# A change to a kernel

A Trainium2 kernel in Tile for eight cores. Each change is traced through the code before it is run; then its result is given, and at the end why.

## The reference

~~~python
import jax, jax.numpy as jnp
from jax import lax
import numpy as np
D_MODEL = 2048
BATCH = 1
SEQ = 1024
DEPTH = 1
CHUNK = 64
MIX_WIDTH = D_MODEL
ATT_WIDTH = MIX_WIDTH // 2
HG_WIDTH = MIX_WIDTH - ATT_WIDTH
ATT_HEAD_DIM = 128
ATT_HEADS = ATT_WIDTH // ATT_HEAD_DIM
ATT_LEFT_CHUNKS = 8
ATT_BAND = ATT_LEFT_CHUNKS + 1
MAX_REL = 128
HG_EXPAND = 128
HG_HEADS = HG_WIDTH // HG_EXPAND
HG_KDIM = HG_EXPAND
HG_FDIM = HG_HEADS * HG_KDIM
HG_VDIM = HG_WIDTH // HG_HEADS
IN_SPLITS = (ATT_WIDTH, ATT_WIDTH, ATT_WIDTH, ATT_WIDTH, HG_FDIM, HG_FDIM, HG_WIDTH, HG_WIDTH)
IN_COLS = sum(IN_SPLITS)
EPS = 1e-6
kernel_name = "hymba_chunkattn_hgrn2_adaln_block"
def _rms(x, g):
    xf = x.astype(jnp.float32)
    y = xf * lax.rsqrt(jnp.mean(xf * xf, axis=-1, keepdims=True) + EPS)
    return (y * g.astype(jnp.float32)).astype(x.dtype)
def _chunk_attention(q, k, v, q_g, k_g, rel_bias):
    B, T, H, dh = q.shape
    N = T // CHUNK
    q = _rms(q, q_g).reshape(B, N, CHUNK, H, dh)
    k = _rms(k, k_g).reshape(B, N, CHUNK, H, dh)
    v = v.reshape(B, N, CHUNK, H, dh)
    pad = ((0, 0), (ATT_LEFT_CHUNKS, 0), (0, 0), (0, 0), (0, 0))
    kp = jnp.pad(k, pad)
    vp = jnp.pad(v, pad)
    band_idx = jnp.arange(N)[:, None] + jnp.arange(ATT_BAND)[None, :]
    kb = kp[:, band_idx].reshape(B, N, ATT_BAND * CHUNK, H, dh)
    vb = vp[:, band_idx].reshape(B, N, ATT_BAND * CHUNK, H, dh)
    scores = jnp.einsum('bnqhd,bnkhd->bnhqk', q, kb).astype(jnp.float32) * (dh ** -0.5)
    qi = jnp.arange(CHUNK)
    kj = jnp.arange(ATT_BAND * CHUNK)
    dist = ATT_LEFT_CHUNKS * CHUNK + qi[:, None] - kj[None, :]
    bias_idx = jnp.clip(dist, -MAX_REL, MAX_REL) + MAX_REL
    bias = rel_bias.astype(jnp.float32)[:, bias_idx]
    valid = (jnp.arange(N)[:, None] + kj[None, :] // CHUNK) >= ATT_LEFT_CHUNKS
    scores = jnp.where(valid[None, :, None, None, :], scores + bias[None, None], -jnp.inf)
    p = jax.nn.softmax(scores, axis=-1).astype(v.dtype)
    out = jnp.einsum('bnhqk,bnkhd->bnqhd', p, vb)
    return out.reshape(B, T, H * dh)
def _hgrn2(q_raw, f_raw, i, lb, o_g):
    B, T, _ = q_raw.shape
    N = T // CHUNK
    out_dtype = i.dtype
    f32 = jnp.float32
    q = jax.nn.silu(q_raw.astype(f32))
    fr = f_raw.astype(f32)
    lb = lb.astype(f32)
    logf = jnp.log(lb + (1.0 - lb) * jax.nn.sigmoid(fr))
    k = (1.0 - lb) * jax.nn.sigmoid(-fr)
    v = i.astype(f32)
    def to_chunks(a, d):
        return a.reshape(B, N, CHUNK, HG_HEADS, d).transpose(1, 0, 3, 2, 4)
    qc, kc, lc = to_chunks(q, HG_KDIM), to_chunks(k, HG_KDIM), to_chunks(logf, HG_KDIM)
    vc = to_chunks(v, HG_VDIM)
    tril = jnp.arange(CHUNK)[:, None] >= jnp.arange(CHUNK)[None, :]
    def step(S, xs):
        qn, kn, vn, ln = xs
        b = jnp.cumsum(ln, axis=2)
        b_last = b[:, :, -1]
        inter = jnp.einsum('bhcd,bhde->bhce', qn * jnp.exp(b), S)
        diff = b[:, :, :, None, :] - b[:, :, None, :, :]
        decay = jnp.exp(jnp.where(tril[None, None, :, :, None], diff, -jnp.inf))
        A = jnp.einsum('bhtd,bhtsd,bhsd->bhts', qn, decay, kn)
        intra = jnp.einsum('bhts,bhse->bhte', A, vn)
        k_dec = kn * jnp.exp(b_last[:, :, None, :] - b)
        S_new = jnp.exp(b_last)[..., None] * S + jnp.einsum('bhsd,bhse->bhde', k_dec, vn)
        return S_new, inter + intra
    S0 = jnp.zeros((B, HG_HEADS, HG_KDIM, HG_VDIM), f32)
    _, o = lax.scan(step, S0, (qc, kc, vc, lc))
    o = o.transpose(1, 0, 3, 2, 4).reshape(B, T, HG_HEADS, HG_VDIM)
    o = _rms(o, o_g)
    return o.reshape(B, T, HG_WIDTH).astype(out_dtype)
def setup_float32(seed: int = 0) -> dict:
    key = jax.random.key(0)
    ks = jax.random.split(key, 16)
    D = D_MODEL
    f32 = jnp.float32
    nrm = lambda k, s: jax.random.normal(k, s, f32)
    return {
        "x": nrm(ks[0], (BATCH, SEQ, D)),
        "c": nrm(ks[1], (BATCH, D)),
        "norm_g": 1.0 + 0.1 * nrm(ks[2], (DEPTH, D)),
        "w_ada": nrm(ks[3], (DEPTH, D, 3 * D)) * D ** -0.5,
        "b_ada": 0.01 * nrm(ks[4], (DEPTH, 3 * D)),
        "w_in": nrm(ks[5], (DEPTH, D, IN_COLS)) * D ** -0.5,
        "q_norm_g": 1.0 + 0.1 * nrm(ks[6], (DEPTH, ATT_HEAD_DIM)),
        "k_norm_g": 1.0 + 0.1 * nrm(ks[7], (DEPTH, ATT_HEAD_DIM)),
        "rel_bias": 0.5 * nrm(ks[8], (DEPTH, ATT_HEADS, 2 * MAX_REL + 1)),
        "lower_bounds": nrm(ks[9], (DEPTH + 1, HG_FDIM)),
        "hg_norm_g": 1.0 + 0.1 * nrm(ks[10], (DEPTH, HG_VDIM)),
        "w_out": nrm(ks[11], (DEPTH, MIX_WIDTH, D)) * MIX_WIDTH ** -0.5,
    }
def reference_float32(x, c, norm_g, w_ada, b_ada, w_in, q_norm_g, k_norm_g, rel_bias,
              lower_bounds, hg_norm_g, w_out):
    B, T, D = x.shape
    lbs = jnp.cumsum(jax.nn.softmax(lower_bounds.astype(jnp.float32), axis=0), axis=0)
    offsets = np.cumsum(IN_SPLITS)[:-1].tolist()
    c_act = jax.nn.silu(c)
    for l in range(DEPTH):
        mod = c_act @ w_ada[l] + b_ada[l]
        shift, scale, gate = jnp.split(mod, 3, axis=-1)
        h = _rms(x, norm_g[l]) * (1.0 + scale[:, None, :]) + shift[:, None, :]
        proj = h @ w_in[l]
        a_q, a_k, a_v, a_z, g_q, g_f, g_i, g_z = jnp.split(proj, offsets, axis=-1)
        hs = (B, T, ATT_HEADS, ATT_HEAD_DIM)
        att = _chunk_attention(a_q.reshape(hs), a_k.reshape(hs), a_v.reshape(hs),
                               q_norm_g[l], k_norm_g[l], rel_bias[l])
        att = att * jax.nn.silu(a_z)
        hg = _hgrn2(g_q, g_f, g_i, lbs[l], hg_norm_g[l]) * jax.nn.silu(g_z)
        y = jnp.concatenate([att, hg], axis=-1) @ w_out[l]
        x = x + gate[:, None, :] * y
    return x
_drawn_inputs = setup_float32
def setup_float32(seed=0):
    import zlib
    import numpy as np
    out = dict(_drawn_inputs(seed))
    spreads = {}
    factors = {'b_ada': 5.985, 'q_norm_g': 8.0, 'k_norm_g': 8.0, 'rel_bias': 3.522, 'lower_bounds': 2.916}
    for name, (base, spread) in spreads.items():
        noise = np.random.default_rng([zlib.crc32(name.encode()), seed]).standard_normal(out[name].shape)
        drawn = base * np.exp(spread * noise) if base else spread * noise
        out[name] = __import__('jax').numpy.asarray(drawn.astype(out[name].dtype))
    for name, factor in factors.items():
        out[name] = (out[name] * factor).astype(out[name].dtype)
    return out
def setup_inputs():
    return {k: jnp.asarray(v).astype(jnp.bfloat16) for k, v in setup_float32(0).items()}
def reference(**inputs):
    out = reference_float32(**{k: v.astype(jnp.float32) for k, v in inputs.items()})
    return jax.tree.map(lambda v: v.astype(jnp.bfloat16), out)
~~~

## The kernel

This version passes the check below.

~~~python
import numpy as np
from concourse import bass, mybir
from concourse.libnrt import PhysicalAddress, get_dma_mask_from_physical, logical_to_physical_core_id
AF = mybir.ActivationFunctionType
ALU = mybir.AluOpType
BF = mybir.dt.bfloat16
F32 = mybir.dt.float32
U8 = mybir.dt.uint8
ALLC = ("core_a", "core_b", "hbm")
EPS = 1e-6
NEG = -1.0e30
PIECES = (1, 1, 2, 2, 2, 2, 2, 2, 2)
SA = 12
KS = 14
HT = 512
WARM0, WARM1, WARM = 6, 8, 1
OUT_GROUPS = ((0, 2), (2, 1), (3, 1), (4, 1), (5, 1), (6, 1), (7, 1))
def input_shard_spec():
    return {"rel_bias": (None, ALLC, None), "lower_bounds": (None, ALLC), "w_ada": (None, ALLC, None), "c": (None, ALLC)}
def _level_masks():
    m = np.zeros((128, 5, 2 * HT // 4), np.uint8)
    s = np.arange(128)[:, None]
    for l in range(5):
        h = 1 << l
        t = np.array([c for c in range(128) if (c // h) % 2 == 1])[None, :]
        ok = (s // (2 * h) == t // (2 * h)) & ((s // h) % 2 == 0)
        m[:, l] = np.tile(ok.astype(np.uint8), (1, 4))
    return m.reshape(128, 5 * 256)
def kernel(tc, ins, outs):
    import ml_dtypes
    nc = tc.nc
    out = outs[0]
    x = ins["x"][0]
    w_in = ins["w_in"][0]
    w_ada = ins["w_ada"][0]
    w_out = ins["w_out"][0]
    groups = [list(range(8))]
    SYNC = mybir.DependencyInfo(mybir.DependencyClass.Sync, mybir.DependencyReason.DATA)
    mask_dram = nc.inline_tensor(_level_masks(), name="lvl_masks")
    ident_dram = nc.inline_tensor(np.eye(128).astype(ml_dtypes.bfloat16), name="ident_c")
    fscr = nc.dram_tensor("bias_scr", [768], BF, kind="Internal")
    ET = mybir.EngineType
    def dep(inst, on, kind=SYNC):
        tc.add_manual_dep(inst.ins, on.ins.name, kind, reason="load behind this instruction")
    def store(cc, g, dst, src, t0, n):
        flat = dst[:].rearrange("p r n c -> p r (n c)")
        for arm in tc.SwitchCoreId([ET.Pool, ET.SP], n=256):
            rank, node = arm.logical % 8, arm.node_id_4
            base = arm.logical - rank
            phys = [logical_to_physical_core_id(base + r, node) for r in range(8)]
            to = PhysicalAddress.from_phys(phys[0], node_id=node)
            masks = [get_dma_mask_from_physical(p, phys[0]) for p in phys]
            if rank:
                inc = masks[rank].bit_count()
                cc.remote_dma(flat[:, rank], src[:].rearrange("p n c -> p (n c)"), remote_sem=cc.sems[g], local_sem=cc.sems[-1], pid=to.pnc, routing_id=to.rid, dma_engine_mask=masks[rank])
                if g == len(OUT_GROUPS) - 1:
                    cc.wait_inc(cc.sems[-1], len(OUT_GROUPS) * inc, acquire_for_writing=[src[:]], block_collective=True)
            else:
                cc.wait_entry_barrier(synchronizes=[flat])
                cc.wait_inc(cc.sems[g], sum(m.bit_count() for m in masks[1:]), acquire=[flat])
                view = out[0].rearrange("(t p) (r c) -> p r t c", p=128, r=8)[:, :, t0:t0 + n, :]
                nc.sync.dma_start(out=view[:, 0], in_=src[:])
                for u in range(n):
                    nc.sync.dma_start(out=view[:, 1:8, u], in_=dst[:, 1:8, u])
    with (
        tc.sbuf_pool(name="const", bufs=1) as cp,
        tc.sbuf_pool(name="big", bufs=1) as bp,
        tc.psum_pool(name="pj", bufs=3, reuse_waits="tile") as pjp,
        tc.psum_pool(name="pw", bufs=3, reuse_waits="tile") as pwp,
        tc.psum_pool(name="psc", bufs=1, reuse_waits="tile") as psc,
    ):
        def pj(shape, dt=F32):
            return pjp.tile(shape, dt, name="pj", tag="pj")
        def pw(shape, dt=F32):
            return pwp.tile(shape, dt, name="pw", tag="pw")
        hpool = tc.sbuf_pool(name="hpool", bufs=1, side="right")
        hp = hpool.__enter__()
        spool = tc.sbuf_pool(name="start", bufs=1)
        sp = spool.__enter__()
        pid = nc.sync.partition_id()
        pidv = nc.vector.partition_id()
        modg = [bp.tile([128, 8, n], F32, name=f"modg{j}") for j, n in enumerate((16, SA, 16, 16 - SA))]
        hg = [hp.tile([128, 8, n, 128], BF, name=f"hg{i}") for i, n in enumerate(PIECES)]
        mixh = [bp.tile([128, 8, HT], BF, name=f"mixh{s}") for s in range(2)]
        mixa = [bp.tile([128, 8, HT], BF, name=f"mixa{s}") for s in range(2)]
        NP = len(PIECES)
        x_sb = sp.tile([128, 2048], BF, name="x_sb")
        xn = sp.tile([128, 16, 128], BF, name="xn")
        prm = sp.tile([2, 128], BF, name="prm")
        prmb = sp.tile([64, 128], BF, name="prmb")
        prm2 = cp.tile([5, 128], BF, name="prm2")
        ident = cp.tile([128, 128], BF, name="ident")
        rb = cp.tile([1, 257], BF, name="rb")
        wm = [sp.tile([128, 2, 2048], BF, name=f"wm{j}") for j in range(2)]
        ws = sp.tile([128, 3, KS, 128], BF, name="ws")
        w_sb = bp.tile([128, 6, 16, 128], BF, name="w_sb")
        w_vi = bp.tile([128, 16, 2, 128], BF, name="w_vi")
        masks = cp.tile([128, 5, 256], U8, name="masks")
        wg = bp.tile([128, 2, 2048], BF, name="wg")
        wo = bp.tile([128, 16, 256], BF, name="wo")
        xr = bp.tile([128, 8, 256], BF, name="xr")
        wav = w_ada.rearrange("(k p) (j c) -> p k j c", p=128, j=3)
        wiv = w_in.rearrange("(k p) (j r s) -> p k j r s", p=128, j=8, r=8)
        TS = {5: 0, 4: 1, 1: 2, 0: 3, 3: 4, 7: 5}
        PA = (5, 4, 1)
        KT = [(hg[i], u) for i, n in enumerate(PIECES) for u in range(n)]
        def load_w(j, k0, k1):
            ks = slice(k0, k1)
            dst = w_vi[:, ks, 0 if j == 2 else 1, :] if j in (2, 6) else w_sb[:, TS[j], ks, :]
            return nc.sync.dma_start(out=dst, in_=wiv[:, ks, j, bass.ds(pid, 1), :].rearrange("p k r s -> p k (r s)"))
        def rhs(k, s):
            t, u = KT[k]
            return t[:, 4 * s:4 * s + 4, u, :]
        def lhs(k, r):
            t, u = KT[k]
            return t[:, r, u, :]
        with tc.collective(
            replica_groups=groups,
            shared_outs=[t[:] for t in (*modg[:2], modg[3], *hg)],
            sems=3 + NP,
        ) as cc:
            sems = list(cc.sems)
            def gather(dst, src, pat, on=None):
                sem = sems.pop()
                inc = cc.remote_dma_broadcast_einops(dst, src, remote_sem=sem, repeat=pat)
                trig = cc.last_trigger
                if on is not None:
                    dep(trig, on)
                cc.wait_inc(sem, inc, acquire=[dst])
                return trig
            start = tc.manual_schedule(engines={ET.PE, ET.DVE, ET.Activation, ET.SP, ET.Pool})
            start.__enter__()
            nc.scalar.preload_act_table_set("natural_log_exp_and_others")
            nc.scalar.dma_start(out=prm[0:2, :], in_=ins["c"].rearrange("o (a p) -> (o a) p", p=128))
            nc.scalar.dma_start(out=wm[1][:, :, 0:256], in_=wav[:, :, 1, 0:256])
            nc.scalar.dma_start(out=ident[:], in_=ident_dram[:, :])
            nc.scalar.dma_start(out=prmb[0:48, :], in_=ins["b_ada"].rearrange("o (a p) -> (o a) p", p=128))
            nc.scalar.dma_start(out=prmb[48:64, :], in_=ins["norm_g"].rearrange("o (a p) -> (o a) p", p=128))
            for i in range(2):
                nc.sync.dma_start(out=x_sb[:, i * 1024:(i + 1) * 1024], in_=x[bass.ds(pid * 128, 128), i * 1024:(i + 1) * 1024])
            nc.sync.dma_start(out=wm[1][:, :, 256:768], in_=wav[:, :, 1, 256:768])
            nc.sync.dma_start(out=wm[1][:, :, 768:SA * 128], in_=wav[:, :, 1, 768:SA * 128])
            for j in PA:
                load_w(j, 0, 2)
            for j in PA[:2]:
                load_w(j, 2, 4)
            warm = sp.tile([128, HT], BF, name="warm")
            nc.vector.memset(warm[:], 0.0)
            ones = cp.tile([128, 128], BF, name="ones")
            nc.vector.memset(ones[:], 1.0)
            epst = cp.tile([128, 1], F32, name="epst")
            nc.vector.memset(epst[:], EPS)
            onef = cp.tile([128, 1], F32, name="onef")
            nc.vector.memset(onef[:], 1.0)
            mhalf = cp.tile([128, 1], F32, name="mhalf")
            nc.vector.memset(mhalf[:], -0.5)
            xt = [pw([128, 4, 128])[:] for _ in range(3)]
            xt.append(pj([128, 4, 128])[:])
            sct = psc.tile([128, 1024], F32, name="sc")
            misc = sct[:, 0:512]
            pprm = sct[:, 512:576].bitcast(BF)
            for i in range(WARM0):
                nc.tensor.matmul(xt[3].rearrange("p a t -> p (a t)"), lhsT=warm[:, 0:128], rhs=warm[:], start=True, stop=True)
            nc.tensor.transpose(pprm[:, 0:2], prm[0:2, :], ident[0:2, 0:2])
            prT = cp.tile([128, 66], F32, name="prT")
            nc.vector.tensor_copy(prT[:, 0:2], pprm[:, 0:2])
            for i in range(WARM1):
                nc.tensor.matmul(xt[3].rearrange("p a t -> p (a t)"), lhsT=warm[:, 0:128], rhs=warm[:], start=True, stop=True)
            def mod_gemv(w, pm, fs, first=True, last=True, o=0):
                for f in fs:
                    for k in range(2):
                        nc.tensor.matmul(pm[:, f - o:f - o + 1], lhsT=w[:, k, f * 128:(f + 1) * 128], rhs=cact[:, k:k + 1], start=(first and f == fs[0] and k == 0), stop=(last and f == fs[-1] and k == 1))
            def mod_send(pm, j, o, n=16):
                m = cp.tile([128, n], F32, name=f"msend{j}")
                return m, nc.vector.tensor_tensor(m[:], pm, b8[:, o:o + n], op=ALU.add)
            def mod_sum(j, m=None):
                if m is None:
                    m = cp.tile([128, 16], F32, name=f"mod{j}")[:]
                nc.vector.tensor_reduce(out=m, in_=modg[j][:].rearrange("p r f -> p f r"), axis=mybir.AxisListType.X, op=ALU.add)
                return m
            xsq = sp.tile([128, 2048], BF, name="xsq")
            ssx = cp.tile([128, 3], F32, name="ssx")
            thc = cp.tile([128, 2], F32, name="thc")
            nc.scalar.activation(thc[:], pprm[:, 0:2], AF.Exp, scale=-1.0)
            nc.scalar.activation(xsq[:, 0:1024], x_sb[:, 0:1024], AF.Square, scale=float(2048 ** -0.5), accum_out=ssx[:, 0:1])
            cact = cp.tile([128, 2], BF, name="cact")
            nc.vector.tensor_scalar(thc[:], thc[:], 1.0, None, op0=ALU.add)
            nc.vector.reciprocal(thc[:], thc[:])
            nc.vector.tensor_tensor(cact[:], thc[:], prT[:, 0:2], op=ALU.mult)
            nc.vector.tensor_tensor_reduce(out=xsq[:, 1024:1536], in0=x_sb[:, 1024:1536], in1=x_sb[:, 1024:1536], scale=1.0 / 2048, scalar=EPS, op0=ALU.mult, op1=ALU.add, accum_out=ssx[:, 1:2])
            nc.scalar.activation(xsq[:, 1536:2048], x_sb[:, 1536:2048], AF.Square, scale=float(2048 ** -0.5), accum_out=ssx[:, 2:3])
            ss01 = cp.tile([128, 1], F32, name="ss01")
            nc.vector.tensor_tensor(ss01[:], ssx[:, 0:1], ssx[:, 1:2], op=ALU.add)
            rsx = cp.tile([128, 1], F32, name="rsx")
            nc.scalar.activation(rsx[:], ssx[:, 2:3], AF.Ln, bias=ss01[:])
            nc.scalar.activation(rsx[:], rsx[:], AF.Exp, scale=-0.5)
            nc.scalar.preload_act_table_set("exp_and_others")
            dhi = cp.tile([128, 128], BF, name="dhi")
            dlo = cp.tile([128, 128], BF, name="dlo")
            b8 = cp.tile([128, 48], F32, name="b8")
            def start_params():
                nc.vector.tensor_copy(prT[:, 2:66], pprm[:, 2:66])
                nc.vector.tensor_scalar(b8[:, 16:32], prT[:, 18:34], 0.125, 0.125, op0=ALU.mult, op1=ALU.add)
            def start_diag():
                nc.vector.tensor_scalar(dhi[:], ident[:], rsx[:], None, op0=ALU.mult)
                nc.vector.scalar_tensor_tensor(dlo[:], ident[:], rsx[:], dhi[:], op0=ALU.mult, op1=ALU.subtract)
            def turn(*aa, part=(0, 1)):
                for i in part:
                    d = (dhi, dlo)[i]
                    for a in aa:
                        nc.tensor.matmul(xt[a % 4][:, a // 4, :], lhsT=x_sb[:, a * 128:(a + 1) * 128], rhs=d[:], start=(i == 0), stop=(i == 1))
            def evac(a, n=1):
                src = xt[a % 4][:, a // 4:a // 4 + n, :]
                dst = xn[:, a:a + 4 * n - 3:4, :]
                if a % 2 == 0:
                    nc.vector.tensor_copy(dst, src)
                else:
                    nc.scalar.copy(dst, src)
            pm1 = misc[:, 0:SA]
            mod_gemv(wm[1], pm1, range(0, 2), last=False)
            nc.tensor.transpose(pprm[:, 2:66], prmb[0:64, :], ident[0:64, 0:64])
            mod_gemv(wm[1], pm1, range(2, 6), first=False, last=False)
            start_params()
            start_diag()
            turn(0, 1, 2, 3)
            mod_gemv(wm[1], pm1, range(6, SA), first=False)
            evac(0)
            msend, msend_i = mod_send(pm1, 1, 16, SA)
            for a in range(1, 4):
                evac(a)
            piece0 = [sum(PIECES[:i]) for i in range(NP + 1)]
            def send_x(i, on=None):
                return gather(hg[i][:], xn[:, piece0[i]:piece0[i + 1], :], "R p a t -> S p R a t", on)
            send_x(0)
            gather(modg[1][:], msend[:], "R p f -> S p R f")
            send_x(1)
            send_x(2)
            frow = cp.tile([1, 768], BF, name="frow")
            brev = sp.tile([128, 640], BF, name="brev")
            bias = cp.tile([128, 640], BF, name="bias")
            for a in range(4, 16, 4):
                turn(*range(a, a + 4))
            for a in (5, 7):
                evac(a, 3)
            dep(load_w(PA[2], 2, 4), msend_i)
            for j in PA:
                load_w(j, 4, 6)
            nc.sync.dma_start(out=rb[:], in_=ins["rel_bias"].rearrange("o h n -> (o h) n"))
            nc.sync.dma_start(out=prm2[3:5, :], in_=ins["lower_bounds"][:, :])
            nc.sync.dma_start(out=prm2[0:1, :], in_=ins["q_norm_g"][:, :])
            nc.sync.dma_start(out=prm2[1:2, :], in_=ins["k_norm_g"][:, :])
            nc.sync.dma_start(out=prm2[2:3, :], in_=ins["hg_norm_g"][:, :])
            nc.scalar.activation(frow[:, 0:256], rb[:, 1:257], AF.Copy, scale=-1.0)
            nc.scalar.activation(frow[:, 256:768], rb[:, 256:257].to_broadcast([1, 512]), AF.Copy, scale=-1.0)
            for i in range(WARM):
                nc.tensor.matmul(sct[:, 512:1024], lhsT=warm[:, 0:128], rhs=warm[:], start=True, stop=True)
            sc_ = cp.tile([128, 16], F32, name="sc_")
            mod_sum(1, sc_[:, 0:SA])
            nc.vector.tensor_tensor(sc_[:, 0:SA], sc_[:, 0:SA], prT[:, 50:50 + SA], op=ALU.mult)
            def scale_w(k0, k1):
                for k in range(k0, k1):
                    nc.vector.tensor_scalar(ws[:, :, k, :], w_sb[:, 0:3, k, :], sc_[:, k:k + 1], None, op0=ALU.mult)
            scale_w(0, 2)
            for j in (0, 32):
                nc.vector.tensor_scalar(b8[:, j:j + 16], prT[:, 2 + j:18 + j], 0.125, None, op0=ALU.mult)
            for a in (4, 6):
                evac(a, 3)
            scale_w(2, 6)
            pf = [pj([128, HT]) for _ in range(2)]
            pq = [pj([128, HT]), pw([128, HT])]
            pk = [pw([128, HT]) for _ in range(2)]
            PAD = ((5, pf), (4, pq), (1, pk))
            bcol = cp.tile([128, 3], F32, name="bcol")
            bhalf = cp.tile([128, 2], F32, name="bhalf")
            def modulate(k):
                t, u = KT[k]
                v = t[:, :, u, :]
                if k not in (11, 13, 15):
                    nc.vector.tensor_scalar(v, v, sc_[:, k:k + 1], sh_[:, k:k + 1], op0=ALU.mult, op1=ALU.add)
                else:
                    nc.scalar.activation(v, v, AF.Identity, bias=sh_[:, k:k + 1], scale=sc_[:, k:k + 1])
            def mm_k(i, k):
                j, dst = PAD[i]
                w = ws[:, i, k, :] if k < KS else w_sb[:, i, k, :]
                return [nc.tensor.matmul(dst[s][:], lhsT=w, rhs=rhs(k, s), start=(k == 0), stop=(k == 15)) for s in range(2)]
            def after(insts, on):
                dep(insts[0], on)
            def head_params():
                pp2 = sct[:, 640:648].bitcast(BF)
                nc.tensor.transpose(pp2[:, 0:5], prm2[0:5, :], ident[0:5, 0:5])
                prT2 = cp.tile([128, 5], F32, name="prT2")
                nc.vector.tensor_copy(prT2[:], pp2[:, 0:5])
                qgf = cp.tile([128, 1], F32, name="qgf")
                nc.vector.tensor_scalar(qgf[:], prT2[:, 0:1], -float(128 ** -0.5), None, op0=ALU.mult)
                kgf = prT2[:, 1:2]
                ogf = cp.tile([128, 1], F32, name="ogf")
                nc.vector.tensor_scalar(ogf[:], prT2[:, 2:3], 0.5, None, op0=ALU.mult)
                lbt = cp.tile([128, 4], F32, name="lbt")
                nc.vector.tensor_tensor(lbt[:, 0:1], prT2[:, 3:4], prT2[:, 4:5], op=ALU.subtract)
                nc.scalar.activation(lbt[:, 0:1], lbt[:, 0:1], AF.Tanh, scale=0.5)
                nc.vector.tensor_scalar(lbt[:, 1:2], lbt[:, 0:1], -0.25, 0.25, op0=ALU.mult, op1=ALU.add)
                nc.vector.tensor_scalar(lbt[:, 2:3], lbt[:, 0:1], 0.25, 0.75, op0=ALU.mult, op1=ALU.add)
                nc.vector.tensor_scalar(lbt[:, 3:4], lbt[:, 1:2], 0.5, None, op0=ALU.mult)
                lbn = cp.tile([128, 1], F32, name="lbn")
                nc.vector.tensor_scalar(lbn[:], lbt[:, 1:2], -0.5, None, op0=ALU.mult)
                return qgf, kgf, ogf, lbt, lbn
            LATE = 14
            for k in range(LATE):
                M = mm_k(0, k)[0]
                for i in (1, 2):
                    mm_k(i, k)
                if k == 0:
                    send_x(3, M)
                    after([load_w(j, 6, 8) for j in PA], M)
                    nc.sync.dma_start(out=fscr[:].unsqueeze(0), in_=frow[:])
                    scale_w(6, 8)
                if k == 1:
                    send_x(4, M)
                    after([load_w(j, 8, 10) for j in PA], M)
                    scale_w(8, 10)
                if k == 2:
                    send_x(5, M)
                    dep(nc.sync.dma_start(out=wm[1][:, :, SA * 128:2048], in_=wav[:, :, 1, SA * 128:2048]), M)
                if k == 7:
                    pm3 = misc[:, 40:56 - SA]
                    mod_gemv(wm[1], pm3, range(SA, 16), o=SA)
                    msend3, _ = mod_send(pm3, 3, 16 + SA, 16 - SA)
                    gather(modg[3][:], msend3[:], "R p f -> S p R f")
                if k == 3:
                    send_x(6, M)
                    dep(nc.sync.dma_start(out=wm[0][:, :, 0:1024], in_=wav[:, :, 0, 0:1024]), M)
                    nc.sync.dma_start(out=wm[0][:, :, 1024:2048], in_=wav[:, :, 0, 1024:2048])
                    for j in PA:
                        load_w(j, 10, 12)
                if k == 4:
                    qgf, kgf, ogf, lbt, lbn = head_params()
                if k == 6:
                    after([load_w(j, 12, 14) for j in PA], M)
                if k == 8:
                    send_x(7, M)
                    scale_w(10, SA)
                    mod_sum(3, sc_[:, SA:16])
                    nc.vector.tensor_tensor(sc_[:, SA:16], sc_[:, SA:16], prT[:, 50 + SA:66], op=ALU.mult)
                    scale_w(SA, KS)
                if k == 9:
                    pm0 = misc[:, 16:32]
                    mod_gemv(wm[0], pm0, range(16))
                    msend0, msend0_i = mod_send(pm0, 0, 0)
                    gather(modg[0][:], msend0[:], "R p f -> S p R f")
                    after([load_w(j, 14, 16) for j in PA], M)
                    nc.sync.dma_start(out=brev[:], in_=bass.AP(fscr, 0, [[1, 128], [1, 640]]))
                if k == 10:
                    last_x = send_x(8, M)
                if k == 11:
                    for k0 in (0, 8):
                        for j in (2, 6):
                            ld = load_w(j, k0, k0 + 8)
                            if k0 == 0 and j == 2:
                                dep(ld, M)
                    nc.gpsimd.tensor_copy(bias[:], brev[:, ::-1])
                    nc.gpsimd.memset(bias[64:128, 0:64], -NEG)
                    nc.gpsimd.memset(bias[0:64, 576:640], -NEG)
                    sh_ = mod_sum(0)
                    shb = cp.tile([128, 16], BF, name="shb")
                    nc.vector.tensor_copy(shb[:], sh_)
                    for a in range(7):
                        modulate(a)
                if k == 12:
                    for i in range(3):
                        for a in range(KS):
                            nc.tensor.matmul(misc[:, 32 + i:33 + i], lhsT=w_sb[:, i, a, :], rhs=shb[:, a:a + 1], start=(i == 0 and a == 0), stop=(i == 2 and a == KS - 1))
                    nc.vector.tensor_copy(bcol[:], misc[:, 32:35])
                    nc.vector.tensor_scalar(bhalf[:], bcol[:, 0:2], 0.5, None, op0=ALU.mult)
                if k == 13:
                    for a in (14, 15, *range(7, 14)):
                        modulate(a)
            dep(nc.sync.dma_start(out=masks[:], in_=mask_dram[:, :].rearrange("p (l f) -> p l f", l=5)), M)
            for j in (0, 7, 3):
                for k0 in (0, 8):
                    load_w(j, k0, k0 + 8)
                if j == 0:
                    nc.sync.dma_start(out=wg[:], in_=wav[:, :, 2, :])
            nc.sync.dma_start(out=wo[:], in_=w_out.rearrange("(k p) (r c) -> p k r c", p=128, r=8)[:, :, bass.ds(pid, 1), :].rearrange("p k r c -> p k (r c)"))
            nc.sync.dma_start(out=xr[:], in_=x.rearrange("(tb p) (r c) -> p tb r c", p=128, r=8)[:, :, bass.ds(pid, 1), :].rearrange("p tb r c -> p tb (r c)"))
            for i in range(3):
                for k in range(LATE, 16):
                    mm_k(i, k)
            start.__exit__(None, None, None)
        with tc.collective(
            replica_groups=groups,
            shared_outs=[t[:] for t in (modg[2], *mixh, mixa[0])],
            sems=4,
        ) as cc:
            sems = list(cc.sems)
            order = tc.manual_schedule(engines={ET.PE})
            order.__enter__()
            spool.__exit__(None, None, None)
            wpool = tc.sbuf_pool(name="work", bufs=2, reuse_waits="tile")
            wp = wpool.__enter__()
            def g4(t, h):
                return t[:].rearrange("p (m w h) -> p m w h", w=2, h=h)
            H = []
            for s in range(2):
                t2 = wp.tile([128, HT], F32, name="t2", tag="t2")
                nc.scalar.activation(t2[:], pf[s][:], AF.Tanh, bias=bhalf[:, 0:1], scale=0.5)
                P = wp.tile([128, HT], F32, name="P")
                nc.vector.tensor_scalar(P[:], t2[:], lbt[:, 1:2], lbt[:, 2:3], op0=ALU.mult, op1=ALU.add)
                kk = wp.tile([128, HT], F32, name="kk")
                nc.vector.tensor_scalar(kk[:], t2[:], lbn[:], lbt[:, 3:4], op0=ALU.mult, op1=ALU.add)
                kb = wp.tile([128, HT], BF, name="kb")
                nc.scalar.copy(kb[:], kk[:])
                Sf = wp.tile([128, HT], F32, name="Sf", tag="Sf")
                nc.gpsimd.memset(Sf[:], 1.0)
                H.append(dict(P=P, kk=kk, kb=kb, Sf=Sf))
            for s in range(2):
                t1 = wp.tile([128, HT], F32, name="t1", tag="t1")
                gate_last = nc.scalar.activation(t1[:], pq[s][:], AF.Tanh, bias=bhalf[:, 1:2], scale=0.5)
                q = wp.tile([128, HT], F32, name="q")
                nc.vector.tensor_scalar(q[:], pq[s][:], bcol[:, 1:2], None, op0=ALU.add)
                nc.vector.scalar_tensor_tensor(q[:], t1[:], 1.0, q[:], op0=ALU.add, op1=ALU.mult)
                qb = wp.tile([128, HT], BF, name="qb")
                nc.scalar.copy(qb[:], q[:])
                H[s].update(q=q, qb=qb, At=wp.tile([128, 4, 128], BF, name="At"))
            kraw = [wp.tile([128, HT], F32, name="kraw", tag="att") for s in range(2)]
            for s in range(2):
                nc.scalar.activation(kraw[s][:], pk[s][:], AF.Identity, bias=bcol[:, 2:3])
            pool_last = []
            def diag(s):
                d = H[s]
                G = pw([128, 4, 128])
                for c in range(4):
                    nc.tensor.matmul(G[:, c, :], lhsT=d["kb"][:, c * 128:(c + 1) * 128], rhs=d["qb"][:, c * 128:(c + 1) * 128], start=True, stop=True)
                nc.vector.tensor_tensor(d["At"][:], G[:], ident[:].unsqueeze(1).to_broadcast([128, 4, 128]), op=ALU.mult)
            def level(s, l):
                d = H[s]
                q, P, kk, At, Sf = d["q"], d["P"], d["kk"], d["At"], d["Sf"]
                h = 1 << l
                m = HT // (2 * h)
                X = wp.tile([128, HT], BF, name="X", bufs=3)
                nc.gpsimd.tensor_tensor(g4(X, h)[:, :, 0, :], g4(kk, h)[:, :, 0, :], g4(Sf, h)[:, :, 0, :], op=ALU.mult)
                nc.vector.tensor_tensor(g4(X, h)[:, :, 1, :], g4(q, h)[:, :, 1, :], g4(P, h)[:, :, 1, :], op=ALU.mult)
                nc.gpsimd.tensor_tensor(g4(Sf, h)[:, :, 0, :], g4(Sf, h)[:, :, 0, :], g4(P, h)[:, :, 1, h - 1:h].to_broadcast([128, m, h]), op=ALU.mult)
                nc.vector.tensor_tensor(g4(P, h)[:, :, 1, :], g4(P, h)[:, :, 1, :], g4(P, h)[:, :, 0, h - 1:h].to_broadcast([128, m, h]), op=ALU.mult)
                G = pw([128, 4, 64])
                for c in range(4):
                    cs = slice(c * 64 // h, (c + 1) * 64 // h)
                    nc.tensor.matmul(G[:, c, :], lhsT=X[:, c * 128:(c + 1) * 128], rhs=g4(X, h)[:, cs, 1, :], start=True, stop=True)
                if l < 5:
                    nc.vector.copy_predicated(
                        At[:].rearrange("p c t -> p (c t)").rearrange("p (m w h) -> p m w h", w=2, h=h)[:, :, 1, :],
                        masks[:, l, :].rearrange("p (m h) -> p m h", h=h),
                        G[:].rearrange("p c t -> p (c t)").rearrange("p (m h) -> p m h", h=h))
                else:
                    for j in range(64 // h):
                        b0 = 2 * h * j
                        nc.scalar.copy(At[b0:b0 + h, :, b0 + h:b0 + 2 * h], G[b0:b0 + h, :, j * h:(j + 1) * h])
            def finish(s):
                d = H[s]
                d["qP"] = qP = wp.tile([128, HT], BF, name="qP")
                nc.vector.tensor_tensor(qP[:], d["q"][:], d["P"][:], op=ALU.mult)
                kS = wp.tile([128, HT], BF, name="kS")
                pool_last.append(nc.gpsimd.tensor_tensor(kS[:], d["kk"][:], d["Sf"][:], op=ALU.mult))
                pks = pw([128, 4, 128], BF)
                for c in range(4):
                    nc.tensor.transpose(pks[:, c, :], kS[:, c * 128:(c + 1) * 128], ident[:])
                d["kST"] = kST = wp.tile([128, 4, 128], BF, name="kST")
                nc.scalar.copy(kST[:], pks[:])
            vi = bp.tile([128, 8, 2, 128], BF, name="vi")
            def state(s):
                d = H[s]
                pd = pw([128, 4, 128])
                for c in range(4):
                    nc.tensor.matmul(pd[:, c, :], lhsT=d["kST"][:, c, :], rhs=vi[:, 4 * s + c, 1, :], start=True, stop=True)
                S = wp.tile([128, 4, 128], F32, name="S", tag="Sf")
                d["S"], d["Sb"] = S, wp.tile([128, 4, 128], BF, name="Sb")
                prev = H[0]["S"][:, 3, :] if s else None
                for c in range(4):
                    if prev is None:
                        nc.vector.tensor_copy(S[:, c, :], pd[:, c, :])
                    else:
                        nc.vector.scalar_tensor_tensor(S[:, c, :], prev, d["P"][:, c * 128 + 127:c * 128 + 128], pd[:, c, :], op0=ALU.mult, op1=ALU.add)
                    prev = S[:, c, :]
                nc.gpsimd.tensor_copy(d["Sb"][:], S[:])
            def sumsq(src):
                sq = wp.tile([128, HT], BF, name="sq")
                nc.scalar.activation(sq[:], src, AF.Square)
                return sq
            norm_last = []
            def rstd(sq):
                p = pw([128, HT])
                nc.tensor.matmul(p[:], lhsT=ones[:], rhs=sq[:], start=True, stop=True)
                r = wp.tile([128, HT], F32, name="r")
                nc.scalar.activation(r[:], p[:], AF.Ln, bias=epst[:], scale=1.0 / 128)
                norm_last.append(nc.scalar.activation(r[:], r[:], AF.Exp, scale=-0.5))
                return r
            def hg_out(s):
                d = H[s]
                po = pw([128, 4, 128])
                for c in range(4):
                    inter = d["Sb"][:, c - 1, :] if c else (H[0]["Sb"][:, 3, :] if s else None)
                    nc.tensor.matmul(po[:, c, :], lhsT=vi[:, 4 * s + c, 1, :], rhs=d["At"][:, c, :], start=True, stop=inter is None)
                    if inter is not None:
                        nc.tensor.matmul(po[:, c, :], lhsT=inter, rhs=d["qP"][:, c * 128:(c + 1) * 128], start=False, stop=True)
                d["po"] = po[:].rearrange("p c t -> p (c t)")
                d["sq"] = sumsq(d["po"])
            def hg_norm(s):
                d = H[s]
                r = rstd(d["sq"])
                d["on"] = on = wp.tile([128, HT], F32, name="on")
                nc.vector.scalar_tensor_tensor(on[:], d["po"], ogf[:], r[:], op0=ALU.mult, op1=ALU.mult)
            kT = bp.tile([128, 2, HT], BF, name="kT")
            qT = bp.tile([128, 2, HT], BF, name="qT")
            kTf = kT[:].rearrange("p s t -> p (s t)")
            att = []
            A = [dict() for _ in range(8)]
            def scores(i_):
                d, (s, c) = A[i_], divmod(i_, 4)
                j0 = max(0, i_ - 4)
                nk = i_ + 1 - j0
                W = nk * 128
                d["j0"], d["nk"] = j0, nk
                sc = psc.tile([128, 1024], F32, name="sc")
                lq = qT[:, s, c * 128:(c + 1) * 128]
                nc.tensor.matmul(sc[:, 0:min(W, 512)], lhsT=lq, rhs=kTf[:, j0 * 128:j0 * 128 + min(W, 512)], start=True, stop=True)
                if W > 512:
                    nc.tensor.matmul(sc[:, 512:W], lhsT=lq, rhs=kTf[:, j0 * 128 + 512:j0 * 128 + W], start=True, stop=True)
                sb = wp.tile([128, 640], F32, name="sb")
                mx = wp.tile([128, 1], F32, name="mx")
                nc.vector.tensor_tensor_reduce(out=sb[:, 0:W], in0=sc[:, 0:W], in1=bias[:, 640 - W:640], scale=1.0, scalar=3.0e38, op0=ALU.add, op1=ALU.min, accum_out=mx[:])
                d["Pm"] = Pm = wp.tile([128, 640], BF, name="Pm", tag="Pm", bufs=3)
                sm = wp.tile([128, 1], F32, name="sm")
                nc.scalar.activation(Pm[:, 0:W], sb[:, 0:W], AF.Exp, scale=-1.0, bias=mx[:], accum_out=sm[:])
                nc.vector.reciprocal(sm[:], sm[:])
                nc.vector.tensor_scalar(Pm[:, 0:W], Pm[:, 0:W], sm[:], None, op0=ALU.mult)
            def probsT(i_):
                d = A[i_]
                nk = d["nk"]
                pt = pw([128, 5, 128], BF)
                for j in range(nk):
                    nc.tensor.transpose(pt[:, j, :], d["Pm"][:, j * 128:(j + 1) * 128], ident[:])
                d["PT"] = PT = wp.tile([128, 5, 128], BF, name="PT")
                if i_ % 2:
                    nc.vector.tensor_copy(PT[:, 0:nk, :], pt[:, 0:nk, :])
                else:
                    nc.scalar.copy(PT[:, 0:nk, :], pt[:, 0:nk, :])
            def values(i_):
                d, (s, c) = A[i_], divmod(i_, 4)
                if c == 0:
                    att.append(wp.tile([128, 4, 128], F32, name="att", tag="att"))
                pa = pw([128, 128])
                for j in range(d["nk"]):
                    nc.tensor.matmul(pa[:], lhsT=vi[:, d["j0"] + j, 0, :], rhs=d["PT"][:, j, :], start=(j == 0), stop=(j == d["nk"] - 1))
                nc.scalar.copy(att[s][:, c, :], pa[:])
            plan = []
            def pump():
                for f in (plan.pop(0) if plan else ()):
                    f()
            def proj(j, s):
                p = pj([128, HT])
                for k in range(16):
                    nc.tensor.matmul(p[:], lhsT=w_sb[:, TS[j], k, :], rhs=rhs(k, s), start=(k == 0), stop=(k == 15))
                    if k % 4 == 3:
                        pump()
                return p
            def preload_ln():
                with tc.issue_after(gate_last.ins):
                    nc.scalar.preload_act_table_set("natural_log_exp_and_others")
            qk = {}
            def qk_sq(j, s, p):
                qk[j, s] = (p, sumsq(p[:]))
            def qk_norm(j, s):
                p, sq = qk[j, s]
                r = rstd(sq)
                dst, g = (kT, kgf) if j == 1 else (qT, qgf[:])
                nc.vector.scalar_tensor_tensor(dst[:, s, :], p[:], g, r[:], op0=ALU.mult, op1=ALU.mult)
            gd = wp.tile([128, 2, 2, 128], BF, name="gd", bufs=1)
            def send_gate():
                pg = pw([128, 16])
                mod_gemv(wg, pg, range(16))
                msend2, _ = mod_send(pg[:], 2, 32)
                gather(modg[2][:], msend2[:], "R p f -> S p R f")
            def make_gate():
                gsum = mod_sum(2)
                gcol = cp.tile([128, 2], F32, name="gcol")
                nc.vector.tensor_copy(gcol[:], gsum[:, bass.ds(pidv * 2, 2)])
                for i in range(2):
                    nc.vector.tensor_scalar(gd[:, 0, i, :], ident[:], gcol[:, i:i + 1], None, op0=ALU.mult)
                    nc.vector.scalar_tensor_tensor(gd[:, 1, i, :], ident[:], gcol[:, i:i + 1], gd[:, 0, i, :], op0=ALU.mult, op1=ALU.subtract)
            def use_gate():
                pg = pw([128, 256])
                for i in range(2):
                    nc.tensor.matmul(pg[:], lhsT=ones[:], rhs=gd[:, i, :, :].rearrange("p i c -> p (i c)"), start=(i == 0), stop=(i == 1))
                gate = cp.tile([128, 256], F32, name="gate")
                nc.scalar.copy(gate[:], pg[:])
                for k in (8, 12, 0, 4):
                    nc.gpsimd.tensor_tensor(wo[:, k:k + 4, :], wo[:, k:k + 4, :], gate[:].unsqueeze(1).to_broadcast([128, 4, 256]), op=ALU.mult)
            from functools import partial as F
            lv = [[F(level, s, l) for s in range(2)] for l in range(7)]
            plan = [[preload_ln, F(qk_sq, 1, 0, kraw[0]), F(qk_sq, 1, 1, kraw[1])], [F(diag, 0)], [F(diag, 1)] + lv[0], [F(qk_norm, 1, 0)] + lv[1], [F(qk_norm, 1, 1)] + lv[2], lv[3], lv[4], []]
            for tp in range(4):
                p = pj([128, 2, 256])
                for u in range(2):
                    for k in range(16):
                        nc.tensor.matmul(p[:, u, :], lhsT=lhs(k, 2 * tp + u), rhs=w_vi[:, k, :, :].rearrange("p j c -> p (j c)"), start=(k == 0), stop=(k == 15))
                    if u == 1:
                        nc.scalar.copy(vi[:, 2 * tp:2 * tp + 2, :, :].rearrange("p u j c -> p u (j c)"), p[:])
                    pump()
            Zp = {}
            def zact(j, s):
                p = Zp[j, s]
                t1 = wp.tile([128, HT], F32, name="t1", tag="t1")
                with tc.issue_after(norm_last[-1].ins):
                    nc.scalar.activation(t1[:], p[:], AF.Tanh, scale=0.5)
                z = wp.tile([128, HT], F32, name="t2", tag="t2")
                nc.vector.scalar_tensor_tensor(z[:], t1[:], 1.0, p[:], op0=ALU.add, op1=ALU.mult)
                Z[j, s] = z
            def mix_h(s):
                m = wp.tile([128, HT], BF, name="mh", tag="m")
                nc.vector.tensor_tensor(m[:], H[s]["on"][:], Z[7, s][:], op=ALU.mult)
                gather(mixh[s][:], m[:], "R p t -> S p R t")
            def mix_a(s):
                m = wp.tile([128, HT], BF, name="ma", tag="m")
                nc.vector.scalar_tensor_tensor(m[:], att[s][:].rearrange("p c t -> p (c t)"), 0.5, Z[3, s][:], op0=ALU.mult, op1=ALU.mult)
                gather(mixa[s][:], m[:], "R p t -> S p R t")
            Z = {}
            plan = [
                [send_gate, F(lv[5][0])], [F(lv[5][1])], [F(lv[6][0])], [F(lv[6][1])],
                [F(finish, 0)], [F(finish, 1), F(qk_norm, 0, 0)], [F(state, 0), make_gate], [F(state, 1), F(scores, 0)],
                [F(hg_out, 0)], [F(qk_norm, 0, 1), F(scores, 1)], [F(hg_norm, 0), F(probsT, 0)], [F(hg_out, 1), F(values, 0)],
                [F(probsT, 1), F(scores, 2)], [F(hg_norm, 1), F(values, 1)], [use_gate, F(scores, 3)], [F(zact, 7, 0), F(mix_h, 0), F(probsT, 2)],
                [F(values, 2), F(scores, 4)], [F(zact, 3, 0), F(probsT, 3)], [F(values, 3), F(scores, 5)], [F(mix_a, 0), F(probsT, 4)],
                [F(zact, 7, 1), F(mix_h, 1), F(values, 4), F(scores, 6)], [F(probsT, 5)], [F(values, 5), F(scores, 7)], [F(probsT, 6)],
            ]
            for s in range(2):
                qk_sq(0, s, proj(0, s))
            for s in range(2):
                for j in (7, 3):
                    Zp[j, s] = proj(j, s)
            zact(3, 1)
        hpool.__exit__(None, None, None)
        opool = tc.sbuf_pool(name="opool", bufs=1, side="right")
        op = opool.__enter__()
        og = [op.tile([128, 8, n, 256], BF, name=f"og{g}") for g, (t0, n) in enumerate(OUT_GROUPS)]
        with tc.collective(
            replica_groups=groups,
            shared_outs=[t[:] for t in (*og, mixa[1])],
            sems=len(OUT_GROUPS) + 2,
            stream="out",
        ) as cc:
            sems = [cc.sems[-2]]
            osend = [bp.tile([128, n, 256], BF, name=f"osend{g}") for g, (t0, n) in enumerate(OUT_GROUPS)]
            pos = [None] * len(OUT_GROUPS)
            def part(g, src, kb_):
                tile0, n = OUT_GROUPS[g]
                if kb_:
                    pos[g] = pj([128, n, 256])
                for u in range(n):
                    s, t0 = (tile0 + u) // 4, (tile0 + u) % 4 * 128
                    for r in range(8):
                        nc.tensor.matmul(pos[g][:, u, :], lhsT=src[s][:, r, t0:t0 + 128], rhs=wo[:, kb_ + r, :], start=(kb_ == 8 and u == 0 and r == 0), stop=(kb_ == 0 and u == n - 1 and r == 7))
            part(0, mixh, 8)
            values(6)
            probsT(7)
            part(0, mixa, 0)
            def emit(g):
                t0, n = OUT_GROUPS[g]
                nc.vector.tensor_tensor(osend[g][:], pos[g][:], xr[:, t0:t0 + n, :], op=ALU.add)
                store(cc, g, og[g], osend[g], t0, n)
            emit(0)
            values(7)
            mix_a(1)
            for g in range(1, len(OUT_GROUPS)):
                part(g, mixh, 8)
                part(g, mixa, 0)
                emit(g)
            order.__exit__(None, None, None)
        opool.__exit__(None, None, None)
        wpool.__exit__(None, None, None)
~~~

## The check

Each version is built for the chip and then run in the instruction-level simulator with its race detector on. The run must end, and the outputs must be finite and agree with the reference within bounds. A version can fail by a data race, a semaphore race, a deadlock, NaN or inf, wrong values, a read of memory that it has not written, or a refusal by the build. The simulator fills memory that was never written with NaN and refuses most reads of bytes that still belong to an earlier tile. Tile gives a tile its slot at its first write; tiles of one tag take their slots in the order in which the code first writes them, while other ready work may be reordered; a deadlock over slots is found when the kernel is built.

## Change 1, to the kernel above

~~~diff
--- before.py
+++ after.py
@@ -87,7 +87,8 @@
         x_sb = sp.tile([128, 2048], BF, name="x_sb")
         xn = sp.tile([128, 16, 128], BF, name="xn")
         prm = sp.tile([2, 128], BF, name="prm")
-        prmb = sp.tile([64, 128], BF, name="prmb")
+        prmb = sp.tile([48, 128], BF, name="prmb")
+        prmg = sp.tile([16, 128], BF, name="prmg")
         prm2 = cp.tile([5, 128], BF, name="prm2")
         ident = cp.tile([128, 128], BF, name="ident")
         rb = cp.tile([1, 257], BF, name="rb")
@@ -135,11 +136,11 @@
             nc.scalar.dma_start(out=wm[1][:, :, 0:256], in_=wav[:, :, 1, 0:256])
             nc.scalar.dma_start(out=ident[:], in_=ident_dram[:, :])
             nc.scalar.dma_start(out=prmb[0:48, :], in_=ins["b_ada"].rearrange("o (a p) -> (o a) p", p=128))
-            nc.scalar.dma_start(out=prmb[48:64, :], in_=ins["norm_g"].rearrange("o (a p) -> (o a) p", p=128))
             for i in range(2):
                 nc.sync.dma_start(out=x_sb[:, i * 1024:(i + 1) * 1024], in_=x[bass.ds(pid * 128, 128), i * 1024:(i + 1) * 1024])
             nc.sync.dma_start(out=wm[1][:, :, 256:768], in_=wav[:, :, 1, 256:768])
             nc.sync.dma_start(out=wm[1][:, :, 768:SA * 128], in_=wav[:, :, 1, 768:SA * 128])
+            nc.sync.dma_start(out=prmg[:], in_=ins["norm_g"].rearrange("o (a p) -> (o a) p", p=128))
             for j in PA:
                 load_w(j, 0, 2)
             for j in PA[:2]:
@@ -199,7 +200,7 @@
             dlo = cp.tile([128, 128], BF, name="dlo")
             b8 = cp.tile([128, 48], F32, name="b8")
             def start_params():
-                nc.vector.tensor_copy(prT[:, 2:66], pprm[:, 2:66])
+                nc.vector.tensor_copy(prT[:, 2:50], pprm[:, 2:50])
                 nc.vector.tensor_scalar(b8[:, 16:32], prT[:, 18:34], 0.125, 0.125, op0=ALU.mult, op1=ALU.add)
             def start_diag():
                 nc.vector.tensor_scalar(dhi[:], ident[:], rsx[:], None, op0=ALU.mult)
@@ -218,12 +219,13 @@
                     nc.scalar.copy(dst, src)
             pm1 = misc[:, 0:SA]
             mod_gemv(wm[1], pm1, range(0, 2), last=False)
-            nc.tensor.transpose(pprm[:, 2:66], prmb[0:64, :], ident[0:64, 0:64])
+            nc.tensor.transpose(pprm[:, 2:50], prmb[:], ident[0:48, 0:48])
             mod_gemv(wm[1], pm1, range(2, 6), first=False, last=False)
             start_params()
             start_diag()
             turn(0, 1, 2, 3)
             mod_gemv(wm[1], pm1, range(6, SA), first=False)
+            nc.tensor.transpose(pprm[:, 50:66], prmg[:], ident[0:16, 0:16])
             evac(0)
             msend, msend_i = mod_send(pm1, 1, 16, SA)
             for a in range(1, 4):
@@ -255,6 +257,7 @@
             for i in range(WARM):
                 nc.tensor.matmul(sct[:, 512:1024], lhsT=warm[:, 0:128], rhs=warm[:], start=True, stop=True)
             sc_ = cp.tile([128, 16], F32, name="sc_")
+            nc.vector.tensor_copy(prT[:, 50:66], pprm[:, 50:66])
             mod_sum(1, sc_[:, 0:SA])
             nc.vector.tensor_tensor(sc_[:, 0:SA], sc_[:, 0:SA], prT[:, 50:50 + SA], op=ALU.mult)
             def scale_w(k0, k1):
~~~

### Trace

1. Hunks in order.
   - `prmb` shrinks from 64 to 48 partitions. A new `prmg` [16,128] BF goes in pool `sp` (256 bytes per partition).
   - The `norm_g` load moves from the scalar queue into `prmb[48:64]` to the sync queue into `prmg[:]`, after the two `wm[1]` loads.
   - `start_params` now copies `prT[:, 2:50]` from `pprm[:, 2:50]`.
   - The first transpose writes `pprm[:, 2:50]` from 48 rows. A second, after `mod_gemv(... range(6, SA) ...)`, writes `pprm[:, 50:66]` from `prmg`.
   - A new vector copy `prT[:, 50:66]` from `pprm[:, 50:66]` is placed after the `WARM` loop and before `mod_sum(1, ...)`.

2. Space. The tiles alive during the start block come to 32768 bytes in `hpool`, 99840 in `big`, about 42 KB in `start` and about 8 KB in `const`. That is near 183 KB against roughly 208 KiB, so 256 more bytes fit.

3. Operands. `prmg[:]` starts at partition 0 and `ident[0:16, 0:16]` matches its 16 rows; `prmb[:]` has 48 rows and pairs with `ident[0:48, 0:48]`. The PSUM page of the Trainium skill says a transpose of 2-byte elements writes two slots as one aligned word. Output column 2 is byte 4 with a run of 48, and column 50 is byte 100 with a run of 16. Both are 4-byte starts with even counts, so every element lands at its own address.

4. Does the later transpose damage the open `pm1` accumulation by clearing bits? `sct` is 1024 fp32, two banks. `misc = sct[:, 0:512]` is the first bank and holds `pm1`; `pprm = sct[:, 512:576].bitcast(BF)` lies in the second. The transpose clears only the second bank's bits, and the `pm1` group has already ended with `range(6, SA)`. No damage.

5. Who writes what `start_params` and its followers read? `b8[:, 16:32]` reads `prT[:, 18:34]`; the loop `for j in (0, 32)` reads `prT[:, 2:18]` and `prT[:, 34:50]`. All are inside 2:50, written by the first transpose and the shortened copy. Columns 50:66 are read only by the two `sc_` multiplies, `prT[:, 50:50 + SA]` and `prT[:, 50 + SA:66]`, both after the new copy.

6. Can the new waits form a ring? The second transpose needs the `prmg` load, which sits on the sync queue behind loads with no manual dependency, and needs vector to have finished reading the same bank in `start_params`, earlier in both streams. `start_params` itself needs only the first transpose. Nothing in that chain waits on the second one, so it advances.

7. What lies between the second transpose and its evacuation? On the tensor queue, in program order: the transpose to `pprm[:, 50:66]`, then `turn` for a = 4, 8, 12 (into `xt`, other tiles), then the one trip of `for i in range(WARM)` with `WARM = 1`:
   `nc.tensor.matmul(sct[:, 512:1024], lhsT=warm[:, 0:128], rhs=warm[:], start=True, stop=True)`.
   Does that cover the transposed bytes? `pprm` columns 50 to 65 are bf16, bytes 100 to 131 of the second bank, which are fp32 columns 537 to 544 of `sct`. The matmul writes 512 to 1023, so yes. `start=True` overwrites rather than adds.

8. What value does it leave? `nc.vector.memset(warm[:], 0.0)` is the only writer of `warm`, so the product is 0.0 everywhere. The new copy is written after this matmul, and Tile orders it as a reader of what the matmul wrote. It therefore gets sixteen zeros, on every schedule; it cannot slip ahead, because the dependency follows program order. In the earlier code the whole `pprm[:, 2:66]` was copied in `start_params`, before the matmul.

9. Consequence. `sc_[:, 0:SA]` becomes sum × 0 = 0 for k = 0 to 11, and the k = 8 block does the same for columns 12 to 15. `scale_w` fills `ws` with zeros. `modulate` yields `v*0 + sh_`, so each `h` row is just the shift, identical for all tokens. Every projection loses its dependence on `x`. Does this become NaN? The norms carry `epst`, the softmax sees equal finite scores plus bias, and the gates are tanh of finite numbers. Everything stays finite, and the mixed result times the gate is far from the reference.

10. Remaining places. The bytes read are written PSUM, so it is not an unwritten read. The matmul and the copy are ordered, so there is no race or bank collision. `head_params` writes `sct[:, 640:648]`, clear of the subject. Collective counts are untouched.

11. Weighing: the only fault found is the warm matmul wiping the transposed `norm_g` before the copy, certain on every schedule. The forecast is a run that ends with finite outputs that disagree with the reference.

Verdict before the run: it gives wrong values (chance of passing: 3 in 100).

### Result

The version gave wrong values.

~~~text
AssertionError: relative error 4.842108e-01 > 2e-2
assert 0.48421076848067135 < 0.02
~~~

## Trying a fix

Steps 7 and 8 found this fault: the relative error 4.842108e-01 against the bound 2e-2 comes from `prT[:, 50:66]` filled with zeros. The repair reads `pprm[:, 50:66]` before the `WARM` matmul; moving only the copy keeps the late `norm_g` load and the split transposes.

~~~diff
--- before.py
+++ after.py
@@ -255,8 +255,8 @@
             nc.scalar.activation(frow[:, 0:256], rb[:, 1:257], AF.Copy, scale=-1.0)
             nc.scalar.activation(frow[:, 256:768], rb[:, 256:257].to_broadcast([1, 512]), AF.Copy, scale=-1.0)
+            nc.vector.tensor_copy(prT[:, 50:66], pprm[:, 50:66])
             for i in range(WARM):
                 nc.tensor.matmul(sct[:, 512:1024], lhsT=warm[:, 0:128], rhs=warm[:], start=True, stop=True)
             sc_ = cp.tile([128, 16], F32, name="sc_")
-            nc.vector.tensor_copy(prT[:, 50:66], pprm[:, 50:66])
             mod_sum(1, sc_[:, 0:SA])
             nc.vector.tensor_tensor(sc_[:, 0:SA], sc_[:, 0:SA], prT[:, 50:50 + SA], op=ALU.mult)
~~~

The copy now precedes the `WARM` matmul in program order, so it reads the transposed `norm_g` and the matmul waits for it. That new tensor wait closes no ring: the copy needs only the second transpose and earlier vector work, and comes before `mod_sum(1, ...)` waits for its gather. Space and counts stay unchanged. Columns 2:50 were already copied in time. A second fault behind the zeros is the small remaining risk. Chance of passing: 95 in 100.

The patched version passed the check.

The pass confirms the cause: with the copy written ahead of the `WARM` matmul, the outputs agree within the bound; the patched version was not run on a chip. The patch cures the fault. Its added order, the zero matmul waiting for the copy, is the one that the shared bytes need. The `norm_g` load on the sync queue and both transposes stay, so no part of the change is given up, and the code shows no other place to mend.

## Why change 1 failed

A matmul with `start=True` replaces what its columns held, as the PSUM page of the Trainium skill says of `first_mm`; program order then decides what a copy reads. Before the change, the copy in `start_params` had taken `norm_g` out of the shared bank ahead of the warm matmul. Every access in the failing version is ordered, so a chip would compute the same zeros (not run).

The trace in hindsight. The forecast of the trace was right, and steps 7 and 8 decided it. One step is false in a side figure. Step 2 counts 99840 bytes in `big` among "The tiles alive during the start block"; that is the sum of everything ever taken from the pool. `vi`, `kT`, `qT` and `osend` (12288 bytes) are requested only after the block ends, leaving 87552 at most. Space was never in danger, so the verdict stands. The failing version was built and ran to the comparison, which settles the doubts over space and a ring of waits; the patched version passed with its one added wait. Neither step 7 nor step 8 rested on left-out lines.

To carry over. When a change delays the copy of a value out of a shared PSUM scratch tile, list every write to the columns that hold the value, between its producer and the new place of the copy: transposes, writes by other engines and warm-up matmuls included.
